# A change to a kernel

A Trainium2 kernel in raw Bass. Each change is traced through the code before it is run; then its result is given, and at the end why.

## The inputs

From the reference program:

~~~python
D_MODEL = 1024
BATCH = 1
SEQ = 512
DEPTH = 2
D_MIX = D_MODEL
D_SGU = D_MIX // 2
SGU_GROUPS = 4
SGU_GROUP_DIM = D_SGU // SGU_GROUPS
CHUNK = 128
D_ATTN = D_MIX - D_SGU
N_HEADS = 4
HEAD_DIM = D_ATTN // N_HEADS // 2
V_HEAD_DIM = 2 * HEAD_DIM
ROT_DIM = HEAD_DIM // 4
ROPE_THETA = 500000.0
Q_BLOCK = 128
D_FF = 2816
CONV_WIDTH = 3
EPS = 1e-6
D_IN = 2 * D_SGU + 3 * D_ATTN
_first_inputs = first_inputs
_narrow_inputs = first_inputs
DEPTH_2 = 1
D_RNN = D_MODEL // 2
RNN_BLOCKS = 8
RNN_BLOCK = D_RNN // RNN_BLOCKS
CONV_WIDTH_2 = 4
LRU_C = 8.0
N_HEADS_2 = 8
HEAD_DIM_2 = 64
N_KV = 2
REP = N_HEADS_2 // N_KV
D_ATT = N_HEADS_2 * HEAD_DIM_2
CMP_LEN = 32
CMP_STRIDE = 16
CMP_HIDDEN = 256
SLC_BLOCK = 64
SLC_TOPK = 16
WINDOW = 512
Q_BLOCK_2 = 64
D_FF_2 = 4 * D_MODEL
NEG = -1e30
FORCED = 1e4
_drawn_inputs = setup_inputs
def setup_inputs(seed=0):
    out = dict(first_inputs(seed))
    for name, value in second_inputs(seed + 1).items():
        if name != "x":
            out[name + "_2"] = value
    return out
def setup_inputs(seed=0):
    import zlib
    import numpy as np
    out = dict(_drawn_inputs(seed))
    spreads = {}
    factors = {'ada_b_2': 4.934,
     'conv_b_2': 7.848,
     'lru_ba_2': 64.0,
     'lru_bx_2': 24.291,
     'cmp_pos_k_2': 8.0,
     'cmp_pos_v_2': 3.628,
     'norm_rnn_out_2': 4.921,
     'norm_att_out_2': 4.714,
     'post_norm_mix_2': 3.405,
     'pre_norm_mlp_2': 3.27,
     'post_norm_mlp_2': 3.619}
    for name, (base, spread) in spreads.items():
        noise = np.random.default_rng([zlib.crc32(name.encode()), seed]).standard_normal(out[name].shape)
        drawn = base * np.exp(spread * noise) if base else spread * noise
        out[name] = __import__('jax').numpy.asarray(drawn.astype(out[name].dtype))
    for name, factor in factors.items():
        out[name] = (out[name] * factor).astype(out[name].dtype)
    return out
~~~

## The kernel

This version passes the check below. Parts that the changes do not touch are left out, as marked.

~~~python
from contextlib import ExitStack
import numpy as np
import concourse.bass as bass
from concourse import mybir
F32 = mybir.dt.float32
F32R = mybir.dt.float32r
I32 = mybir.dt.int32
ALU = mybir.AluOpType
ACT = mybir.ActivationFunctionType
AX = mybir.AxisListType
P = 128
S = 512
NT = S // P
D = 1024
DT = D // P
DEPTH = 2
HALF = D // 2
HT = HALF // P
HEADS = 4
# ... lines 20 to 23 left out
EPS = 1e-6
# ... lines 25 to 28 left out
ROT = 16
# ... lines 30 to 32 left out
LOOK = 3
LO_PARTS = 4
ADA_AT = (4, 5, 6, 8, 10, 11, 12, 13)
SLOPES = [2.0 ** (-8.0 * (h + 1) / HEADS2) for h in range(HEADS2)]
# ... lines 37 to 46 left out
ADA_T = 6 * DT
ADA_W = ADA_T * P // 2
FT = 2 * FF // P
# ... lines 50 to 56 left out
def constants():
    ident = np.eye(P, dtype=np.float32)
    half = ROT // 2
# ... lines 60 to 75 left out
    spread = np.stack([0.125 / np.array(SLOPES[e::2], np.float32) for e in range(2)])
    spread = np.repeat(spread, P // 2, axis=0).astype(np.float32)
    return np.concatenate([ident, rot.T, causal, alibi, alibi_c, invf, seen, slopes, spread], axis=1)
C_ID, C_ROT, C_CAUSAL, C_ALIBI = 0, P, 2 * P, 2 * P + S
# ... lines 80 to 83 left out
C_QSCALE = C_SLOPE + HEADS2
# ... lines 85 to 87 left out
        self.kind, self.quarters, self.g0 = kind, quarters, g0
# ... lines 89 to 94 left out
def plan():
    order, g = {}, 0
    def add(name, kind, quarters):
        nonlocal g
        order[name] = Stripe(kind, quarters, g)
        order[name].index = len(order) - 1
        g += quarters
    for l in range(DEPTH):
        for name, kind in (("vs", "T"), ("u", "F"), ("va", "T")):
# ... lines 104 to 109 left out
        for j in range(1, FG):
            add(("up", l, j), "U", 4)
# ... lines 112 to 114 left out
    add(("kvs",), "F", 4)
    add(("cmp", 0), "C", 4)
    add(("kw",), "W", 3)
# ... lines 118 to 125 stand in the diff
        add(("ff2", j - 1), "D4", 4)
    add(("ff2", FG2 - 1), "D4", 4)
    mixed = {"kvs": ("kvs",), "cmp0": ("cmp", 0), "kw": ("kw",), "cmp1": ("cmp", 1), "g_rnn": ("g_rnn",)}
    first = order["kvs",].g0
    for i, (name, q) in enumerate(MIXED):
# ... lines 131 to 133 left out
def raw_quarter(kind, raw, q):
    if kind == "F":
        return raw[:, :].rearrange("p (k c) -> p k c", k=DT)[:, :, q * P:(q + 1) * P]
    if kind == "Q":
        c = (q % 2) * 256 + (q // 2) * P
        return raw[:, :].rearrange("p (k c) -> p k c", k=DT)[:, :, c:c + P]
    if kind == "W":
        w = (P, P, 24)[q]
        return raw[:, 0:DT * 280].rearrange("p (k c) -> p k c", k=DT)[:, :, q * P:q * P + w]
    if kind in ("T", "C"):
        return raw[:, q * 1024:(q + 1) * 1024]
# ... lines 145 to 150 stand in the diff
    if kind in ("F", "U", "Q"):
        return part[:, slot, :].rearrange("p (k c) -> p k c", k=DT)
    if kind == "W":
        w = (P, P, 24)[q]
# ... lines 155 to 160 stand in the diff
    def __init__(self):
        self.n, self.f, self.use = [0] * 8, [0] * 8, {}
    def take(self, key, bank, quarter=None, counted=True):
        self.use[key] = (bank, self.n[bank], self.f[bank], quarter)
        self.n[bank] += 1
        if quarter is None and counted:
            self.f[bank] += 1
    def turned(self, key, bank):
        self.use[key] = (bank, self.n[bank], self.f[bank], None)
        self.f[bank] += 1
# ... lines 171 to 184 left out
def beside_units():
    beside, ready = {}, {}
    def add(tile, steps):
        k = 0
        for n, count in steps:
            beside[n] = (tile, k, count)
            k += count
        assert k == (DT if tile[0] == "q2" else HT)
        ready[n + 1] = tile
# ... lines 194 to 205 left out
UNITS = attention_units()
NU = len(UNITS)
PV_BEFORE = [sum(1 for x in UNITS[:v] if x[1] != "c") for v in range(NU + 1)]
def bank_plan(st):
# ... lines 210 to 214 left out
    def norm(e, bank=7):
        b.take(("norm", e), 3 if e == ("final",) else bank, counted=False)
        b.take(("rstd", e), bank)
        if e == ("final",):
            b.take(("rstd", ("mix2",)), 5)
# ... lines 220 to 302 left out
    b.take(("q2", 0), 6, st["q2",].g0)
    b.take(("norm", ("rnn",)), 7, counted=False)
# ... lines 305 to 312 stand in the diff
                b.take(("S2", n, m), 2 * (n % 2) + m)
        if 0 <= n - 2 < NU:
            for m in range(2):
                b.turned(("T2", n - 2, m), 4 + m)
        u = n - 3
# ... lines 318 to 329 stand in the diff
        b.n[4 + t] += 2 * FG2
    for m in range(DT):
        b.take(("yT", m), m % 4)
    b.take(("norm", ("post_mlp",)), 4, counted=False)
    return b
def norm_plan():
    out, sq, adds, sums = {}, 0, 0, 0
    def add(e, k):
        nonlocal sq, adds, sums
        out[e] = (len(out), sq, k, adds, sums)
        sums += HEADS if e[0] == "sub" else 1
        sq += k
        if e not in RING:
            adds += k - sums_of(e)
    for l in range(DEPTH):
# ... lines 345 to 357 stand in the diff
        for name, n in (("sgu", HT), ("sub", HEADS), ("act", 2 * FG)):
            out[(name, l)] = k
            k += n
    for name, n in (("mix2", DT), ("cmp", 2), ("rnn", HT), ("att", HT), ("mlp", DT), ("act2", 4 * FG2)):
# ... lines 362 to 365 left out
def build(nc, a):
    STR = plan()
    BK = bank_plan(STR)
    NRM = norm_plan()
    SPL = split_plan()
    stripes = list(STR.values())
    by_quarter = sorted(((st, q) for st in stripes for q in range(st.quarters)), key=lambda x: x[0].at[x[1]])
    with ExitStack() as ctx:
        def sb(name, shape, dt=F32, where=ctx):
            return where.enter_context(nc.sbuf_tensor(name, shape, dt))
        def sem(name):
            return ctx.enter_context(nc.semaphore(name))
        rt = sb("rt", [P, HEADS * NT])
        rstd = sb("rstd", [P, HEADS * NT + 1])
        ms = sb("ms", [P, 2 * NT])
        cpar = sb("cpar", [P, 17])
        small = sb("small", [P, 48])
        fgw = sb("fgw", [P, DT, 2])
        sb("to_tiles", [P, 88])
        raw = [sb(f"raw{i}", [P, 4096]) for i in range(2)]
        w_hi = sb("w_hi", [P, 4, 1024], F32R)
# ... lines 387 to 390 left out
        n_hi = sb("n_hi", [P, DT, S], F32R)
        n_lo = sb("n_lo", [P, DT, S], F32R)
        zb = sb("zb", [P, 4096])
        zc = sb("zc", [P, 2048])
        with ExitStack() as part:
            za = sb("za", [P, 4096], F32, part)
        x_hi = sb("x_hi", [P, 4, S], F32R)
        x_lo = sb("x_lo", [P, 4, S], F32R)
        zy = sb("zy", [P, 4096])
        with ExitStack() as part:
            tb = sb("tb", [P, 3, S], F32, part)
        cb_hi = sb("cb_hi", [P, 16, 64], F32R)
        sb("rest_of_tb", [P, S])
        sq = sb("sq", [P, 2, S])
        ss = sb("ss", [P, 2, S])
        blkw = sb("blkw", [P, 2, HT, P])
        with ExitStack() as part:
            rotF = sb("rotF", [P, 2, S], F32, part)
        cb_lo = sb("cb_lo", [P, 16, 64], F32R)
        zd = sb("zd", [P, 3328])
        cw2 = [sb(f"cw2_{i}", [P, 2, P]) for i in range(2)]
        ones = sb("ones", [P, P])
# ... lines 413 to 416 left out
        banks = ctx.enter_context(nc.psum_tensor("ps", [P, 8 * S], F32))
        ps = [banks[:, i * S:(i + 1) * S] for i in range(8)]
        full = [sem(f"full{i}") for i in range(8)]
        free = [sem(f"free{i}") for i in range(8)]
        landed = [sem(f"landed{i}") for i in range(2)]
        whi_ready, wlo_ready = sem("whi_ready"), sem("wlo_ready")
        quarter_done = sem("quarter_done")
# ... lines 424 to 434 left out
        h_set = sem("h_set")
# ... lines 436 to 438 left out
        rawhi_ready, rawlo_ready = sem("rawhi_ready"), sem("rawlo_ready")
        u_scaled, up_scaled = sem("u_scaled"), sem("up_scaled")
        val_ready, hi_ready, lo_ready = sem("val_ready"), sem("hi_ready"), sem("lo_ready")
        dve_seq = sem("dve_seq")
        act_seq = sem("act_seq")
        vss_ready, vroot_ready, vn_ready, qk_ready = (sem("vss_ready"), sem("vroot_ready"), sem("vn_ready"),
                                                      sem("qk_ready"))
        max_ready, exp_ready, probs_ready, pv_done = (sem("max_ready"), sem("exp_ready"), sem("probs_ready"),
                                                      sem("pv_done"))
        conv_begun, conv_tap, silu_done, par_ready = (sem("conv_begun"), sem("conv_tap"), sem("silu_done"),
                                                      sem("par_ready"))
        xr_begun, gate_set, decay_ready, rootm_ready, rnn_ready, gr_ready = (
            sem("xr_begun"), sem("gate_set"), sem("decay_ready"), sem("rootm_ready"), sem("rnn_ready"),
            sem("gr_ready"))
        sp_abs, sp_ready = sem("sp_abs"), sem("sp_ready")
        sub_root, sub_rstd = sem("sub_root"), sem("sub_rstd")
        y_zero, y_sent = sem("y_zero"), sem("y_sent")
# ... lines 456 to 461 stand in the diff
                e.wait_ge(full[b], f + 1)
            else:
                e.wait_ge(quarter_done, quarter + 1)
            return ps[b]
        def emptied(e, key):
            b, n = BK[key][:2]
            e.wait_ge(free[b], n + 1)
        def freed(key):
            return free[BK[key][0]]
        def tiles(buf, k=4):
            return buf.rearrange("p (t s) -> p t s", t=k)
        ident = const[:, C_ID:C_ID + P]
# ... lines 474 to 512 left out
        mod = more[:, 0:ADA_T]
        gs1, gs2, pg1, pg2 = (more[:, 48 + 8 * i:56 + 8 * i] for i in range(4))
# ... lines 515 to 527 left out
        ghid = tiles(zd[:, 2624:2752], 2)
        hidden = zd[:, 1152:1408]
        rn = [zy[:, i * 512:(i + 1) * 512] for i in range(8)]
        decays, inputs = rn[0:4], rn[4:8]
        roots = [zc[:, 0:512], zd[:, 1408:1920], zd[:, 1920:2432], zd[:, 2752:3264]]
        rb = [zc[:, i * 512:(i + 1) * 512] for i in range(4)]
# ... lines 534 to 539 stand in the diff
        def landed_value(st):
            return 32 * (st.index // 2 + 1)
        def row_view(name):
# ... lines 543 to 550 left out
        def _(sp):
            def room(name):
                i = STR[name].index
                if i >= 2:
                    old = stripes[i - 2]
                    sp.wait_ge(whi_ready, old.end())
# ... lines 557 to 561 left out
            def load_f(name, w):
                slot = room(name)
# ... lines 564 to 566 left out
            def load_qk(l, i):
                slot = room(("qk", l, i))
# ... lines 569 to 571 left out
            def load_out(name, l, k0):
                slot = room((name, l))
# ... lines 574 to 667 left out
            for name, k0 in (("out2r", 0), ("out2", HT)):
                slot = room((name,))
# ... lines 670 to 700 left out
        def _(pool):
            pool.memset(ones[:, :], 1.0).then_inc(ones_set, 1)
            pool.memset(eps, EPS).then_inc(ones_set, 1)
# ... lines 704 to 706 left out
            def lo(g, value, used):
                st, q = by_quarter[g]
                if used is not None:
                    pool.wait_ge(quarter_done, used)
                pool.wait_ge(whi_ready, value)
                parts = (split_quarter(st.kind, w_lo, g % 4, q), raw_quarter(st.kind, raw[st.index % 2], q),
# ... lines 713 to 725 stand in the diff
                        pool.affine_select(out=sguw, in_=sguw, compare_op=ALU.is_ge, fill=0.0, base=0,
                                           pattern=[[0, DEPTH * 4], [-1, P]], channel_multiplier=1)\
# ... lines 728 to 735 left out
        def _(act):
# ... lines 737 to 739 left out
            def hi(g, landed_at, used):
                st, q = by_quarter[g]
# ... lines 742 to 749 left out
            def ensure(upto):
                for g in range(ahead[0], min(upto, len(by_quarter))):
                    first = [first_in[g], 16] if g < 2 else [landed[0], 32]
                    hi(g, first if g < 3 else landed_value(by_quarter[g][0]), g - 3 if g >= 4 else None)
                ahead[0] = max(ahead[0], min(upto, len(by_quarter)))
            def square(e, i, src, ready, scale=1.0):
                _, _, _, adds, sums = NRM[e]
                act.wait_ge(*ready)
                if i < sums_of(e):
                    used = sums + max(i - 1, 0)
                    if used >= 1:
                        act.wait_ge(sums_ready, used)
                    dst = ss[:, i % 2, :]
                else:
                    n = adds + i - sums_of(e)
                    if n >= 2:
                        act.wait_ge(sq_used, n - 1)
                    dst = sq[:, n % 2, :]
                act.activation(dst, src, ACT.Square, scale=scale).then_inc(sq_ready, 1)
            def ring_square(e, f, src, ready):
                act.wait_ge(*ready)
                if f >= 4:
                    act.wait_ge(ring_used, RING[e] + f - 3)
                act.activation(ring[f % 4], src, ACT.Square).then_inc(sq_ready, 1)
# ... lines 774 to 776 left out
            def root(e, width):
                num, sums = NRM[e][0], NRM[e][4]
                n = NT * HEADS if e[0] == "sub" else NT
                b = BK["norm", e][0]
                act.wait_ge(sums_ready, sums + n // NT)
                if num >= 1:
                    act.wait_ge(rstd_ready, num)
                act.activation(rt[:, 0:n], ps[b][:, 0:n], ACT.Sqrt, bias=eps, scale=1.0 / width)\
                    .then_inc(free[b], 1)
            def split_hi(k, src, dst):
                act.wait_ge(val_ready, k + 1)
                act.activation(dst, src, ACT.Copy).then_inc(hi_ready, 1)
            def split_tiles(name, count, at, shift=None):
                for f in range(count):
                    k = SPL[name] + f
                    if shift is None:
                        split_hi(k, tb[:, k % 3, :], n_hi[:, at + f, :])
                    else:
                        act.wait_ge(val_ready, k + 1)
                        act.activation(n_hi[:, at + f, :], tb[:, k % 3, :], ACT.Identity, bias=shift(f))\
                            .then_inc(hi_ready, 1)
# ... lines 798 to 1095 left out
            def turned_out(v):
                _, br, i = UNITS[v]
# ... lines 1098 to 1108 left out
            for n in range(NU + 4):
# ... lines 1110 to 1119 left out
                if n < NU:
                    hp, br, i = UNITS[n]
                    act.wait_ge(max_ready, 32 + n + 1)
                    for m in range(2):
                        slope = SLOPES[2 * hp + m]
                        if br == "c":
                            sc = scores2[n % 3][:, 0, 124 * m:124 * m + 124]
                            act.activation(sc, sc, ACT.Exp, scale=slope).then_inc(exp_ready, 1)
                        else:
                            sc = scores2[n % 3][:, m, 0:(i + 1) * P]
                            c = 2 * (n % 2) + m
                            act.activation(sc, sc, ACT.Exp, bias=nmx[:, c:c + 1], scale=slope,
                                           accum_out=lsum[:, c:c + 1]).then_inc(exp_ready, 1)
                if 0 <= n - 2 < NU and UNITS[n - 2][1] == "c":
                    turned_out(n - 2)
                if n >= 12 and (n - 12) % 9 == 0:
# ... lines 1136 to 1159 stand in the diff
                if not first:
                    act.wait_ge(lo_ready, SPL["act2",] + 4 * j)
                for t in range(4):
                    run_ahead(t)
                    act.wait_ge(quarter_done, STR["ff1", 0].g0 + t + 1 if first else gq + t + 1 + 8 * (j - 1))
                    act.activation(rb[t], ps[t][:, :], ACT.Relu).then_inc(free[t], 1)
                if last:
                    run_ahead(4)
                    run_ahead(5)
                    act.wait_ge(quarter_done, gq + 4 + 8 * (j - 1))
# ... lines 1170 to 1203 left out
        def _(dve):
            chain = [0]
            def link(ins):
                chain[0] += 1
                ins.then_inc(dve_seq, 1)
                dve.wait_ge(dve_seq, chain[0])
            def add_square(e, i):
                _, sq0, _, adds, _ = NRM[e]
                k = sums_of(e)
                if i < k:
                    return
                n = adds + i - k
                dve.wait_ge(sq_ready, sq0 + i + 1)
                if i >= 2 * k:
                    dve.wait_ge(sq_used, n + 1 - k)
                c = i % k
                dve.tensor_tensor(ss[:, c, :], ss[:, c, :], sq[:, n % 2, :], ALU.add).then_inc(sq_used, 1)
            def norm_rstd(e):
                emptied(dve, ("norm", e))
                dve.reciprocal(rstd[:, 0:NT], rt[:, 0:NT]).then_inc(rstd_ready, 1)
                return filled(dve, ("rstd", e))[:, :]
            def rstd_read(e):
                b = BK["rstd", e][0]
                dve.tensor_copy(rstd[:, HEADS * NT:HEADS * NT + 1], ps[b][:, S - 1:S]).then_inc(free[b], 1)
            def split_lo(k, src, hi_, lo_):
                dve.wait_ge(hi_ready, k + 1)
                dve.tensor_tensor(lo_, src, hi_, ALU.subtract).then_inc(lo_ready, 1)
# ... lines 1231 to 1235 left out
                dve.tensor_copy(factor, norm_rstd(e)).then_inc(freed(("rstd", e)), 1)
                emptied(dve, ("rstd", e))
            def norm_split(e, name, count, src, gain, at, shift=None):
                factors = norm_rstd(e) if e != ("mix2",) else filled(dve, ("rstd", e))[:, :]
                def lo_(f):
                    k = SPL[name] + f
                    hi_ = n_hi.bitcast(F32)[:, at + f, :]
                    if shift is None:
                        split_lo(k, tb[:, k % 3, :], hi_, n_lo[:, at + f, :])
                    else:
                        dve.wait_ge(hi_ready, k + 1)
                        dve.scalar_tensor_tensor(n_lo[:, at + f, :], tb[:, k % 3, :], shift(f), hi_,
                                                 ALU.add, ALU.subtract).then_inc(lo_ready, 1)
                for f in range(count):
                    k = SPL[name] + f
                    t = tb[:, k % 3, :]
                    if k >= 3:
                        dve.wait_ge(lo_ready, k - 2)
                    dve.scalar_tensor_tensor(t, src(f), gain(f), factors, ALU.mult, ALU.mult).then_inc(val_ready, 1)
                    if f >= 1:
                        lo_(f - 1)
                rstd_read(e)
                lo_(count - 1)
# ... lines 1259 to 1267 left out
            def angles():
                dve.wait_ge(lam_in, 16 * 8)
                for i in range(2):
                    ins = dve.tensor_tensor(lamp[:, 2 * i:2 * i + 2, :], lamv[:, 4 * i:4 * i + 2, :],
# ... lines 1272 to 1346 left out
            for l in range(DEPTH):
# ... lines 1348 to 1439 left out
                            dve.tensor_tensor_reduce(scores[n % 2][:, m, 0:w], filled(dve, ("S", l, n, m))[:, 0:w],
                                                     causal[:, S - w:S], 1.0, LOWEST, ALU.add, ALU.max,
                                                     mxs[:, c:c + 1]).then_inc(freed(("S", l, n, m)), 1)
# ... lines 1443 to 1553 left out
                def ada_step(k):
# ... lines 1555 to 1558 left out
                    else:
                        dve.wait_ge(ada_used, DT * l + k)
                        ins = dve.scalar_tensor_tensor(ada_sum, ada_w, cpar[:, 16:17], ada_sum, ALU.mult, ALU.add)
# ... lines 1562 to 1603 left out
            for t in range(HT):
                dve.wait_ge(xr_begun, t + 1)
                b = filled(dve, ("x_rnn", t))
                for back in (1, 2, 3):
                    ins = dve.scalar_tensor_tensor(xc[:, t, back:S], b[:, 0:S - back],
# ... lines 1609 to 1649 left out
            for n in range(NU + 4):
# ... lines 1651 to 1654 left out
                    dve.tensor_copy(factor, filled(dve, ("rstd", ("rnn",)))[:, :]).then_inc(freed(("rstd", ("rnn",))), 1)
# ... lines 1656 to 1717 left out
                if 0 <= v < NU and v % 9 == 8:
                    hp = v // 9
                    dve.wait_ge(pv_done, 32 + PV_BEFORE[v + 1])
                    dve.tensor_copy(oT[:, hp, :], ps[6][:, :]).then_inc(freed(("O2", hp)), 1)
                    emptied(dve, ("O2", hp))
                if n >= 13 and (n - 13) % 9 == 0:
# ... lines 1724 to 1749 stand in the diff
            gq = STR["ff1", 1].g0
            def square_steps(j):
                for t in range(4):
                    dve.wait_ge(free[t], n0[t] + j + 1)
                    dve.tensor_tensor(rb[t], rb[t], rb[t], ALU.mult).then_inc(val_ready, 1)
            def ff2_steps(quarter, after=None, tiles_=range(DT)):
                for m in tiles_:
                    if after is not None and m == DT - 2:
                        dve.wait_ge(tile6_done, 2)
                    else:
                        dve.wait_ge(quarter_done, quarter + m // 2 + 1)
                    dve.tensor_tensor(y[:, m, :], y[:, m, :], ps[4 + m % 4][:, :], ALU.add)\
                        .then_inc(free[4 + m % 4], 1)
# ... lines 1763 to 1780 left out
            ff2_steps(gq + 8 * (FG2 - 1), ("post_mlp",))
# ... lines 1782 to 1787 left out
            for t in range(NT):
                for j in range(2):
                    part = out_rows[:, t, j * S:(j + 1) * S]
# ... lines 1791 to 1793 left out
        def _(pe):
            def bank(key):
                b, n = BK[key][:2]
                if n:
                    pe.wait_ge(free[b], n)
                return ps[b]
            def quarter(g):
                pe.wait_ge(whi_ready, g + 1)
                pe.wait_ge(wlo_ready, g + 1)
                return w_hi[:, g % 4, :], w_lo[:, g % 4, :]
            def product(out, l_hi, l_lo, r_hi, r_lo, start, stop):
                pe.matmul(out, l_hi, r_hi, start=start, stop=False)
                pe.matmul(out, l_hi, r_lo, start=False, stop=False)
                return pe.matmul(out, l_lo, r_hi, start=False, stop=stop)
# ... lines 1808 to 1818 left out
            def ring_sums(e, fs, weights):
                out = ps[BK["norm", e][0]]
                width = weights(0).shape[1]
                for f in fs:
                    if f == 0:
                        bank(("norm", e))
                    pe.wait_ge(sq_ready, NRM[e][1] + f + 1)
                    for t in range(NT):
                        last = pe.matmul(out[:, t * width:(t + 1) * width], ring[f % 4][:, t * P:(t + 1) * P], weights(f),
                                         start=(f == 0 and t == 0), stop=(f == DT - 1 and t == NT - 1))
                    last.then_inc(ring_used if f < DT - 1 else sums_ready, 1)
            def spread(e, c0=0, norm=None):
                pe.wait_ge(rstd_ready, NRM[norm or e][0] + 1)
                out = bank(("rstd", e))
                for t in range(NT):
                    last = pe.transpose(out[:, t * P:(t + 1) * P], rstd[:, c0 + t:c0 + t + 1].to_broadcast([P, P]), ident)
                last.then_inc(full[BK["rstd", e][0]], 1)
            def norm_sum(e):
                norm_sums(e)
                spread(e)
# ... lines 1839 to 1939 left out
            for l in range(DEPTH):
# ... lines 1941 to 2064 left out
                parts = [quarter(g0), quarter(g0 + 1)]
                outs = [bank(("outa", l, m)) for m in range(4)]
                for k in range(HT):
                    pe.wait_ge(lo_ready, SPL["sub", l] + k + 1)
                    for m in range(4):
                        wh, wl = parts[m // 2]
# ... lines 2071 to 2073 left out
                        if k == HT - 1:
                            last.then_inc(quarter_done if m % 2 else full[BK["outa", l, m][0]], 1)
                    if k == 0:
                        head_sums(HEADS - 1)
                    if k == 1:
                        pe.wait_ge(rstd_ready, NRM["sub", l][0] + 1)
                        spread_head(HEADS - 1)
# ... lines 2081 to 2087 stand in the diff
                        pe.wait_ge(wlo_ready, g + t + 1 + turn)
                        pe.wait_ge(free[t], n0[t] + j)
                    def one(t, k):
                        wh, wl = w_hi[:, (g + t) % 4, :], w_lo[:, (g + t) % 4, :]
                        last = product(ps[t][:, :], wh[:, k * P:(k + 1) * P], wl[:, k * P:(k + 1) * P],
                                       n_hi[:, k, :], n_lo[:, k, :], k == 0, k == DT - 1)
                        if k == DT - 1:
                            last.then_inc(quarter_done, 1)
                    if split is not None:
                        ready(0)
                        ready(1)
                        for k in range(DT):
# ... lines 2100 to 2105 stand in the diff
                        for k in range(DT):
                            pe.wait_ge(rawlo_ready, RAW[raw] + k + 1)
                            one(0, k)
                            one(1, k)
                            if k == 5:
                                norm_sums(raw)
# ... lines 2112 to 2117 left out
                def down(g, j, turn, kn, split, beside=None, x_h=x_hi, x_l=x_lo, slot=0):
                    pe.wait_ge(lo_ready, split + kn * j + kn)
                    for q in range(4):
                        pe.wait_ge(whi_ready, g + q + 1 + turn)
                        pe.wait_ge(wlo_ready, g + q + 1 + turn)
                        wh, wl = w_hi[:, (g + q) % 4, :], w_lo[:, (g + q) % 4, :]
# ... lines 2124 to 2236 left out
            def query_products(t, first, count):
                wh, wl = quarter(STR["q2",].g0 + t)
                if first == 0:
                    bank(("q2", t))
                out = ps[BK["q2", t][0]]
                for k in range(first, first + count):
                    last = product(out[:, :], wh[:, k * P:(k + 1) * P], wl[:, k * P:(k + 1) * P],
# ... lines 2244 to 2260 stand in the diff
            norm_sums(("rnn",))
            query_products(0, 7, 1)
            block_results(1)
            def beside_products(n):
                if n not in BESIDE:
                    return
                (name, t), first, count = BESIDE[n]
                if name == "q2":
                    query_products(t, first, count)
# ... lines 2270 to 2276 stand in the diff
                if n == 0:
                    beside_products(n)
# ... lines 2279 to 2321 left out
                if 0 <= v < NU and UNITS[v][1] != "c":
# ... lines 2323 to 2334 left out
                    for kt in range(i + 1):
                        for m in range(2):
                            last = pe.matmul(outs[m], v2[0 if br == "s" else 1][:, kt, 64 * g:64 * g + 64],
# ... lines 2338 to 2368 stand in the diff
            up(gq, FG2 - 1)
            down(gq + 4, FG2 - 2, 8 * (FG2 - 2), 4, SPL["act2",])
            def rows_of_y(first, end):
                for m in range(first, end):
                    pe.wait_ge(y_scaled, m + 1)
                    to_rows(("yT", m), y[:, m, :])
# ... lines 2375 to 2400 left out
~~~

## The check

Each version is built for the chip and then run in the instruction-level simulator with its race detector on. The run must end, and the outputs must be finite and agree with the reference within bounds. A version can fail by a data race, a semaphore race, a deadlock, NaN or inf, wrong values, a read of memory that it has not written, or a refusal by the build. The simulator fills memory that was never written with NaN and refuses most reads of bytes that still belong to an earlier tile.

## Change 1, to the kernel above

~~~diff
--- before.py
+++ after.py
@@ -118,8 +118,8 @@
     add(("cmp", 1), "C", 4)
     add(("g_rnn",), "F", 4)
     add(("q2",), "F", 4)
-    add(("out2r",), "D4", 4)
-    add(("out2",), "D4", 4)
+    add(("out2r",), "H", 4)
+    add(("out2",), "H", 4)
     add(("ff1", 0), "F", 4)
     for j in range(1, FG2):
         add(("ff1", j), "F", 4)
@@ -145,6 +145,9 @@
     if kind == "U":
         v = raw[:, :].rearrange("p (h k c) -> p h k c", h=2, k=DT)
         return v[:, q % 2, :, (q // 2) * P:(q // 2 + 1) * P]
+    if kind == "H":
+        v = raw[:, :].rearrange("p (k c) -> p k c", k=4)
+        return v[:, 2 * (q % 2):2 * (q % 2) + 2, (q // 2) * S:(q // 2 + 1) * S]
     k = int(kind[1])
     return raw[:, 0:k * D].rearrange("p (k c) -> p k c", k=k)[:, :, q * 256:(q + 1) * 256]
 def split_quarter(kind, part, slot, q):
@@ -155,6 +158,8 @@
         return part[:, slot, 0:DT * w].rearrange("p (k c) -> p k c", k=DT)
     if kind in ("T", "C"):
         return part[:, slot, :]
+    if kind == "H":
+        return part[:, slot, :].rearrange("p (k c) -> p k c", k=2)
     k = int(kind[1])
     return part[:, slot, 0:k * 256].rearrange("p (k c) -> p k c", k=k)
 class Banks:
@@ -305,8 +310,8 @@
     b.take(("rstd", ("rnn",)), 6)
     for t in range(1, 4):
         b.take(("q2", t), 7, st["q2",].g0 + t)
-    for m in range(DT):
-        b.take(("out2r", m), 7, st["out2r",].g0 + m // 2 if m % 2 else None)
+    for i in range(2 * NT):
+        b.take(("out2r", i), 7, st["out2r",].g0 + 2 * (i // NT) + 1 if i % NT == NT - 1 else None)
     for n in range(NU + 4):
         if n < NU:
             for m in range(2):
@@ -318,12 +323,16 @@
         if 0 <= u < NU and u % 9 == 1:
             b.take(("O2", u // 9), 6, counted=False)
     norm(("att",), 6)
-    for m in range(DT):
-        b.take(("out2", m), m % 6, st["out2",].g0 + m // 2 if m % 2 else None)
-    norm(("post_mix",))
-    for f in range(DT):
-        b.take(("hT", f), f % 4)
-    norm(("mlp",), 6)
+    for half in range(2):
+        b.take(("pg1_row", half), half)
+    for t in range(NT):
+        b.take(("out2", 0, t), t, st["out2",].g0 + 1 if t == NT - 1 else None)
+    for f, k in enumerate((4, 5, 7, 4, 5, 7, 4, 5)):
+        b.take(("hT", f), k)
+    for t, k in enumerate((6, 7, 4, 5)):
+        b.take(("out2", 1, t), k, st["out2",].g0 + 3 if t == NT - 1 else None)
+    for f, k in enumerate((6, 7, 4, 2, 3, 5, 7, 4)):
+        b.turned(("hN", f), k)
     b.ffn2 = list(b.n)
     for t in range(4):
         b.n[t] += FG2
@@ -345,13 +354,13 @@
         add(("attn", l), DT)
         add(("sub", l), HEADS)
         add(("ffn", l), DT)
-    for e, k in ((("final",), DT), (("rnn",), HT), (("att",), HT), (("post_mix",), DT),
-                 (("mlp",), DT), (("post_mlp",), DT)):
+    for e, k in ((("final",), DT), (("rnn",), HT), (("att",), HT), (("post_mlp",), DT)):
         add(e, k)
     return out
 def sums_of(e):
     return HEADS if e[0] == "sub" else 1
-RING = {("final",): 0, ("mlp",): DT - 1}
+RING = {("final",): 0}
+GAINED = [(0, 0), (1, 0), (2, 0), (0, 1), (3, 0), (1, 1), (2, 1), (3, 1)]
 def split_plan():
     out, k = {}, 0
     for l in range(DEPTH):
@@ -456,6 +465,9 @@
         y_scaled, out_set = sem("y_scaled"), sem("out_set")
         turn_out = sem("turn_out")
         tile6_done = sem("tile6_done")
+        y_squared, y_eps, y_root, y_gained = sem("y_squared"), sem("y_eps"), sem("y_root"), sem("y_gained")
+        rows_set, h_squared, h_eps, h_root = sem("rows_set"), sem("h_squared"), sem("h_eps"), sem("h_root")
+        diag_ready = sem("diag_ready")
         def filled(e, key):
             b, _, f, quarter = BK[key]
             if quarter is None:
@@ -534,6 +546,12 @@
         y = tiles(zy[:, :], DT)
         y_rnn = [n_f32[:, m // HT, HT + m % HT, :] for m in range(DT)]
         out_rows = tiles(zb[:, :])
+        y_token = [[zy[:, t * D + half * S:t * D + half * S + S] for half in range(2)] for t in range(NT)]
+        y_gain = [[za[:, t * D + half * S:t * D + half * S + S] for half in range(2)] for t in range(NT)]
+        pg1_row = [rotF[:, half, :] for half in range(2)]
+        ysum, hsum = tiles(small[:, 12:20], 2), tiles(small[:, 20:28], 2)
+        diag = tiles(ss[:, 0, :])
+        squared = [sq[:, 0, :], sq[:, 1, :]] + [zd[:, i * S:(i + 1) * S] for i in range(6)]
         y_rows = tiles(raw[(STR["ff2", FG2 - 1].index + 1) % 2][:, :])
         def ffn_h(l, f):
             return free[4 + f % 4], BK.ffn[l][4 + f % 4] + 2 * (FG - 1) + f // 4 + 1
@@ -713,13 +731,26 @@
                          split_quarter(st.kind, w_hi.bitcast(F32), g % 4, q))
                 n = parts[0].shape[1]
                 count = min(n, LO_PARTS)
-                for i in range(count):
-                    c = slice(i * n // count, (i + 1) * n // count)
-                    last = pool.tensor_tensor(parts[0][:, c], parts[1][:, c], parts[2][:, c], ALU.subtract)
+                for i in range(LO_PARTS if st.kind == "H" else count):
+                    if st.kind == "H":
+                        c = (i // 2, slice(i % 2 * 256, i % 2 * 256 + 256))
+                        part = [v[:, c[0], c[1]] for v in parts]
+                    else:
+                        c = slice(i * n // count, (i + 1) * n // count)
+                        part = [v[:, c] for v in parts]
+                    last = pool.tensor_tensor(part[0], part[1], part[2], ALU.subtract)
                 last.then_inc(wlo_ready, 1)
+            def row_gains():
+                for half in range(2):
+                    emptied(pool, ("pg1_row", half))
+                for t, half in GAINED:
+                    emptied(pool, ("out2", half, t))
+                    pool.tensor_tensor(y_gain[t][half], y_token[t][half], pg1_row[half], ALU.mult).then_inc(y_gained, 1)
             done = 0
             for first, groups in [(STR["up", l, 1].g0, FG) for l in range(DEPTH)] + [(STR["ff1", 1].g0, FG2)]:
                 for g in range(done, first):
+                    if g == STR["ff1", 0].g0:
+                        row_gains()
                     lo(g, g + 1, g - 3 if g >= 4 else None)
                     if g == 3:
                         pool.wait_ge(sguw_in, 16)
@@ -1136,24 +1167,64 @@
                     f = (n - 12) // 9
                     square(("att",), f, oT[:, f, :], (freed(("O2", f)), BK["O2", f][1] + 1))
             rnn_part(DT - 2)
+            for half in range(2):
+                act.activation(pg1_row[half], filled(act, ("pg1_row", half))[:, :], ACT.Copy)\
+                    .then_inc(freed(("pg1_row", half)), 1)
             root(("att",), HALF)
             rnn_part(DT - 1)
-            split_tiles(("att",), HT, 0)
-            for m in range(DT):
-                ensure(STR["out2",].g0 + m // 2 + LOOK + 1)
-                square(("post_mix",), m, y[:, m, :], (freed(("out2", m)), BK["out2", m][1] + 1))
-            root(("post_mix",), D)
-            ensure(STR["ff1", 0].g0 + 4)
             def to_rows(rows_, key, f):
                 act.activation(rows_[:, :, f * P:(f + 1) * P], tiles(filled(act, key)), ACT.Copy).then_inc(freed(key), 1)
+            for f in range(HT):
+                k = SPL["att",] + f
+                split_hi(k, tb[:, k % 3, :], n_hi[:, f, :])
+                if f == 1:
+                    ensure(STR["out2",].g0 + 4)
+                if f:
+                    to_rows(out_rows, ("hT", f - 1), f - 1)
+            for f in range(HT - 1, DT):
+                to_rows(out_rows, ("hT", f), f)
+            def y_square(t, half):
+                emptied(act, ("out2", half, t))
+                act.activation(squared[NT * half + t], y_token[t][half], ACT.Square, scale=D ** -0.5,
+                               accum_out=ysum[:, half, t:t + 1]).then_inc(y_squared, 1)
+            def y_rows_root(t):
+                act.wait_ge(y_eps, 1)
+                act.wait_ge(y_squared, NT + t + 1)
+                act.activation(rt[:, t:t + 1], ysum[:, 1, t:t + 1], ACT.Sqrt, bias=ms[:, t:t + 1]).then_inc(y_root, 1)
+            def h_squares(t):
+                for half in range(2):
+                    act.wait_ge(rows_set, 2 * t + half + 1)
+                    act.activation(squared[2 * t + half], out_rows[:, t, half * S:half * S + S], ACT.Square, scale=D ** -0.5,
+                                   accum_out=hsum[:, half, t:t + 1]).then_inc(h_squared, 1)
+                act.wait_ge(h_eps, t + 1)
+                act.wait_ge(h_squared, 2 * t + 2)
+                act.activation(rt[:, NT + t:NT + t + 1], hsum[:, 1, t:t + 1], ACT.Sqrt, bias=ms[:, NT + t:NT + t + 1])\
+                    .then_inc(h_root, 1)
+            for t in range(NT):
+                y_square(t, 0)
+            ensure(STR["ff1", 0].g0 + 1)
+            y_square(0, 1)
+            y_rows_root(0)
+            ensure(STR["ff1", 0].g0 + 2)
+            y_square(1, 1)
+            y_rows_root(1)
+            h_squares(0)
+            y_square(2, 1)
+            y_rows_root(2)
+            h_squares(1)
+            y_square(3, 1)
+            y_rows_root(3)
+            h_squares(2)
+            h_squares(3)
             for f in range(DT):
-                ring_square(("mlp",), f, h[:, f, :], (h_set, DT + f + 1))
-                if f >= 2:
-                    to_rows(out_rows, ("hT", f - 2), f - 2)
-            root(("mlp",), D)
-            for f in range(DT - 2, DT):
-                to_rows(out_rows, ("hT", f), f)
-            split_tiles(("mlp",), DT, 0, lambda f: mod[:, 24 + f:25 + f])
+                k = SPL["mlp",] + f
+                shift, gain = mod[:, 24 + f:25 + f], gs2[:, f:f + 1]
+                b = filled(act, ("hN", f))
+                act.activation(n_hi[:, f, :], b[:, :], ACT.Identity, bias=shift, scale=gain).then_inc(hi_ready, 1)
+                act.wait_ge(lo_ready, k - 2)
+                act.activation(tb[:, k % 3, :], b[:, :], ACT.Identity, bias=shift, scale=gain).then_inc(val_ready, 1)
+                if f in (1, 3):
+                    ensure(STR["ff1", 0].g0 + 3 + f // 2)
             n0 = BK.ffn2
             gq = STR["ff1", 1].g0
             def ff1_steps(j, first, run_ahead, last=False):
@@ -1724,26 +1795,48 @@
                     add_square(("att",), (n - 13) // 9)
             add_square(("att",), HT - 1)
             norm_split(("att",), ("att",), HT, lambda f: oT[:, f, :], lambda f: col("norm_att_out_2", f), 0)
-            for m in range(DT):
-                emptied(dve, ("out2r", m))
-                dve.tensor_tensor(y[:, m, :], y_rnn[m], filled(dve, ("out2", m))[:, :], ALU.add)\
-                    .then_inc(freed(("out2", m)), 1)
-                if m:
-                    add_square(("post_mix",), m - 1)
-            add_square(("post_mix",), DT - 1)
-            for m in range(4, DT):
-                emptied(dve, ("out2", m))
-            def add_normed(e, gain):
-                factors = norm_rstd(e)
-                for f in range(DT):
-                    link(dve.scalar_tensor_tensor(y[:, f, :], y[:, f, :], gain[:, f:f + 1], factors,
-                                                  ALU.mult, ALU.mult))
-                    dve.tensor_tensor(h[:, f, :], h[:, f, :], y[:, f, :], ALU.add).then_inc(h_set, 1)
-                rstd_read(e)
-            add_normed(("post_mix",), pg1)
-            dve.wait_ge(h_set, 2 * DT)
-            norm_split(("mlp",), ("mlp",), DT, lambda f: h[:, f, :], lambda f: gs2[:, f:f + 1], 0,
-                       lambda f: mod[:, 24 + f:25 + f])
+            def y_add(t, half):
+                emptied(dve, ("out2r", half * NT + t))
+                dve.tensor_tensor(y_token[t][half], y_rnn[half * NT + t], filled(dve, ("out2", half, t))[:, :], ALU.add)\
+                    .then_inc(freed(("out2", half, t)), 1)
+            def new_rows(t):
+                dve.wait_ge(y_root, t + 1)
+                link(dve.reciprocal(rstd[:, t:t + 1], rt[:, t:t + 1]))
+                for half in range(2):
+                    if t == 0:
+                        for f in range(HT * half, HT * half + HT):
+                            emptied(dve, ("hT", f))
+                    dve.wait_ge(y_gained, GAINED.index((t, half)) + 1)
+                    part = out_rows[:, t, half * S:half * S + S]
+                    dve.scalar_tensor_tensor(part, y_gain[t][half], rstd[:, t:t + 1], part, ALU.mult, ALU.add)\
+                        .then_inc(rows_set, 1)
+                dve.wait_ge(h_squared, 2 * t + 1)
+                dve.tensor_scalar(ms[:, NT + t:NT + t + 1], hsum[:, 0, t:t + 1], EPS, None, ALU.add).then_inc(h_eps, 1)
+            def row_factor(t):
+                dve.wait_ge(h_root, t + 1)
+                link(dve.reciprocal(rstd[:, NT + t:NT + t + 1], rt[:, NT + t:NT + t + 1]))
+                dve.tensor_scalar(diag[:, t, :], ident, rstd[:, NT + t:NT + t + 1], None, ALU.mult)\
+                    .then_inc(diag_ready, 1)
+            for t in range(NT):
+                y_add(t, 0)
+            y_add(0, 1)
+            dve.wait_ge(y_squared, NT)
+            dve.tensor_scalar(ms[:, 0:NT], ysum[:, 0, :], EPS, None, ALU.add).then_inc(y_eps, 1)
+            y_add(1, 1)
+            new_rows(0)
+            y_add(2, 1)
+            new_rows(1)
+            row_factor(0)
+            y_add(3, 1)
+            new_rows(2)
+            row_factor(1)
+            new_rows(3)
+            row_factor(2)
+            row_factor(3)
+            for f in range(DT):
+                k = SPL["mlp",] + f
+                dve.wait_ge(val_ready, k + 1)
+                split_lo(k, tb[:, k % 3, :], n_hi.bitcast(F32)[:, f, :], n_lo[:, f, :])
             dve.memset(zy[:, :], 0.0).then_inc(y_zero, 1)
             dve.wait_ge(y_zero, 1)
             n0 = BK.ffn2
@@ -2081,7 +2174,7 @@
                 for m in range(4, DT):
                     out_tile("outa", m, n_hi[:, HT:DT, :], n_lo[:, HT:DT, :])
                 n0 = BK.ffn[l]
-                def up(g, j, split=None, raw=None):
+                def up(g, j, split=None, raw=None, beside=None):
                     turn = 8 * (j - 1) if split is None and raw is None else 0
                     def ready(t):
                         pe.wait_ge(whi_ready, g + t + 1 + turn)
@@ -2100,6 +2193,8 @@
                             pe.wait_ge(lo_ready, split + k + 1)
                             one(0, k)
                             one(1, k)
+                            if beside is not None:
+                                beside(k)
                     if raw is not None:
                         ready(0)
                         ready(1)
@@ -2244,17 +2339,31 @@
                                    n_hi[:, k, :], n_lo[:, k, :], k == 0, k == DT - 1)
                 if first + count == DT:
                     last.then_inc(quarter_done, 1)
-            def out_products(name, m, first, count):
-                wh, wl = quarter(STR[name,].g0 + m // 2)
+            def row_products(name, key, half, t, first, count):
                 if first == 0:
-                    bank((name, m))
-                out = ps[BK[name, m][0]]
+                    bank(key)
+                out = ps[BK[key][0]]
                 for k in range(first, first + count):
-                    c = k * 256 + m % 2 * P
-                    last = product(out[:, :], wh[:, c:c + P], wl[:, c:c + P], n_hi[:, k, :], n_lo[:, k, :],
-                                   k == 0, k == HT - 1)
+                    wh, wl = quarter(STR[name,].g0 + 2 * half + k // 2)
+                    c = k % 2 * S
+                    last = product(out[:, :], n_hi[:, k, t * P:(t + 1) * P], n_lo[:, k, t * P:(t + 1) * P],
+                                   wh[:, c:c + S], wl[:, c:c + S], k == 0, k == HT - 1)
                 if first + count == HT:
-                    last.then_inc(quarter_done if m % 2 else full[BK[name, m][0]], 1)
+                    if t == NT - 1:
+                        last.then_inc(quarter_done, 2)
+                    else:
+                        last.then_inc(full[BK[key][0]], 1)
+            def to_rows(key, src):
+                out = bank(key)
+                for t in range(NT):
+                    last = pe.transpose(out[:, t * P:(t + 1) * P], src[:, t * P:(t + 1) * P], ident)
+                last.then_inc(full[BK[key][0]], 1)
+            def gain_row(half):
+                out = bank(("pg1_row", half))
+                for i in range(4):
+                    f = 4 * half + i
+                    last = pe.transpose(out[:, i * P:(i + 1) * P], pg1[:, f:f + 1].to_broadcast([P, P]), ident)
+                last.then_inc(full[BK["pg1_row", half][0]], 1)
             query_products(0, 0, 3)
             block_turn(1)
             query_products(0, 3, 4)
@@ -2270,7 +2379,7 @@
                     return
                 if t == 0 and first == 0:
                     pe.wait_ge(lo_ready, SPL["rnn",] + HT)
-                out_products("out2r", t, first, count)
+                row_products("out2r", ("out2r", t), t // NT, t % NT, first, count)
             for key in (("kvs", 2), ("kw",), ("vsel", "rows"), ("vwin", "rows"), ("cout", 0)):
                 emptied(pe, key)
             for n in range(NU + 4):
@@ -2338,31 +2447,54 @@
                                              pT2[PV_BEFORE[v] % 2][:, m, kt * P:(kt + 1) * P],
                                              start=False, stop=(br == "w" and kt == i))
                     last.then_inc(pv_done, 1)
-            out_products("out2r", DT - 2, 0, HT)
+            def rnn_products(i):
+                row_products("out2r", ("out2r", i), i // NT, i % NT, 0, HT)
+            def h_rows(f):
+                to_rows(("hT", f), h[:, f, :])
+            for half in range(2):
+                gain_row(half)
+            rnn_products(DT - 2)
             norm_sums(("att",))
-            out_products("out2r", DT - 1, 0, HT)
+            rnn_products(DT - 1)
             spread(("att",))
+            pe.wait_ge(h_set, DT)
+            for f in range(HT - 1):
+                h_rows(f)
             for k in range(HT):
                 pe.wait_ge(lo_ready, SPL["att",] + k + 1)
-                for m in range(HT):
-                    out_products("out2", m, k, 1)
-            for m in range(HT, DT):
-                out_products("out2", m, 0, HT)
-            norm_sum(("post_mix",))
-            def to_rows(key, src):
-                out = bank(key)
                 for t in range(NT):
-                    last = pe.transpose(out[:, t * P:(t + 1) * P], src[:, t * P:(t + 1) * P], ident)
-                last.then_inc(full[BK[key][0]], 1)
-            for f in range(DT):
-                ring_sums(("mlp",), range(f, f + 1), lambda f: ones[:, 0:1])
-                if f:
-                    to_rows(("hT", f - 1), h[:, f - 1, :])
-            to_rows(("hT", DT - 1), h[:, DT - 1, :])
-            spread(("mlp",))
+                    row_products("out2", ("out2", 0, t), 0, t, k, 1)
+                h_rows(HT - 1 + k)
+            row_products("out2", ("out2", 1, 0), 1, 0, 0, HT)
+            h_rows(DT - 1)
+            for t in range(1, NT):
+                row_products("out2", ("out2", 1, t), 1, t, 0, HT)
+            def scaled_columns(t, f):
+                out = bank(("hN", f)) if t == 0 else ps[BK["hN", f][0]]
+                last = pe.matmul(out[:, t * P:(t + 1) * P], out_rows[:, t, f * P:(f + 1) * P], diag[:, t, :],
+                                 start=True, stop=True)
+                if t == NT - 1:
+                    last.then_inc(full[BK["hN", f][0]], 1)
+            def streamed_first(count):
+                g = STR["ff1", 0].g0
+                pe.wait_ge(whi_ready, g + 1)
+                pe.wait_ge(free[0], BK.ffn2[0])
+                for _ in range(count):
+                    pe.matmul(ps[0][:, :], w_hi[:, g % 4, 0:P], w_hi[:, g % 4, 0:S], start=True, stop=True)
+            streamed_first(8)
+            for t in range(NT):
+                if t == NT - 1:
+                    streamed_first(4)
+                pe.wait_ge(diag_ready, t + 1)
+                for f in range(DT - 2):
+                    scaled_columns(t, f)
+            def last_columns(k):
+                if k in (1, 2):
+                    for t in range(NT):
+                        scaled_columns(t, DT - 3 + k)
             n0 = BK.ffn2
             gq = STR["ff1", 1].g0
-            up(STR["ff1", 0].g0, 0, SPL["mlp",])
+            up(STR["ff1", 0].g0, 0, SPL["mlp",], beside=last_columns)
             with pe.Fori(1, FG2 - 1) as j:
                 up(gq, j)
                 down(gq + 4, j - 1, 8 * (j - 1), 4, SPL["act2",])
~~~

### Trace

**Step 1. Hunks.**
- plan: `out2r`, `out2` change kind D4 to H.
- raw_quarter/split_quarter: H view [P,2,512].
- bank_plan: out2r i in bank 7; pg1_row in 0,1; out2 half 0 in 0-3; hT in 4,5,7,4,5,7,4,5; out2 half 1 in 6,7,4,5; hN turned in 6,7,4,2,3,5,7,4.
- norm_plan/RING: post_mix and mlp dropped; GAINED added.
- Nine semaphores; views on zy, za, rotF, small, ss, sq, zd.
- Pool: H split, `row_gains`.
- ACT: pg1 copy, early `to_rows`, y and h squares, hN split.
- DVE: y_add, new_rows, row_factor, split_lo.
- PE: row_products, gain_row, h_rows, scaled_columns, streamed_first, `beside`.

**Step 2. Weight layout.** Quarter q takes k = 2(q%2)..+1 and columns 512(q//2)..+511. The product uses quarter `2 * half + k // 2` and `c = k % 2 * S`: k=0 gives quarter 0, c 0; k=3 half 1 gives quarter 3, c 512. These agree. The Pool split covers (0,0:256), (0,256:512), (1,0:256), (1,256:512), so all 1024 elements. The product n[:,k,token].T @ w gives [token, feature], 512 fp32 in one bank.

**Step 3. quarter_done.** Does adding 2 break a wait? out2r tile 3 lifts it to g0+2, and its `filled` wait is g0+2(0)+1+1 = g0+2. Tile 7 gives g0+4. out2 (0,3) and (1,3) give the same pattern. A slot is released later than before, never earlier. The loop's `ensure` calls and `rnn_part` are left out; whether one needs g0+1 before tile 3 cannot be seen. After the loop, ACT's `ensure(out2.g0+4)` needs out2r.g0+4, present since rnn_part(7) has read tile 7. `ensure(ff1.g0+1)` and `+2` need out2.g0+1 and +2, met by (0,3). Quarters ff1+2 and +3 need out2.g0+3 and +4, met by (1,3).

**Step 4. Banks 4, 5, 7 at the tail.** PE puts hT0,1,2 in 4,5,7, then after k=0 hT3 in 4. This needs to_rows(0), which ACT does at f=1 after an ensure that does not need hT3. hT4 and hT5 follow to_rows(1), (2) at f=2, 3. hT6 after k=3 needs to_rows(3), the first of the following loop. hT7 needs to_rows(4). out2 (1,1), (1,2), (1,3) need hT5, hT6, hT7 emptied. ACT empties all of them before its first y_square, so no cycle. out2(1,0) in bank 6 waits for the att rstd_read.

**Step 5. hN banks.** `turned` raises f but not n, and hN is never freed. What protects reuse? hN6 goes to bank 7 over hN1 at k=1, after `pe.wait_ge(lo_ready, split + k + 1)` = SPL+2. That lo waited val_ready of f=1, whose ACT copy was the second read of hN1. hN7 over hN2 in bank 4 comes at k=2, after SPL+3. hN3, hN4 sit in banks 2, 3; ff1 t=2,3 start after lo_ready SPL+8. ACT needs only hN0..5 before k=1 and 2 happen, so there is no circular wait.

**Step 6. Split order.** ACT writes n_hi, waits `lo_ready` k-2, writes tb[k%3]. DVE waits val k+1 and hi k+1. The slot's old reader is k-3, covered. n_hi[:,4:8] and n_lo[:,4:8] held y_rnn, whose last read y_add(3,1) precedes diag 3. Only hN0..5 precede `up`, and all of them need diag 3.

**Step 7. Row norms.** (x/32)^2 summed over 1024 is the mean. `ysum` half 1 plus bias half 0 + EPS is rooted, the reciprocal follows, and `link` orders rstd before its use as scalar, as the Trainium skill's VectorE page asks of a same-engine read-after-write. Pool supplies y*pg1, with pg1 turned so that column iP+j holds pg1[j, 4half+i]. out_rows becomes h + rstd*y*pg1, then diag scales tokens and turns rows to features. gs2 and shift are per partition there. The arithmetic matches the old path.

**Step 8. Cross waits, by hand.** DVE: y_add (0..3,0), (0,1), eps, (1,1), new_rows(0). ACT: four squares, (0,1), root 0, (1,1), root 1, h_squares(0). new_rows(0) needs y_gained 1 and 4; Pool's fourth is (0,1). Its tail needs h_squared 1, from ACT after rows_set 1. Middle: new_rows(1) needs y_root 2 and gained 2, 6, the sixth being (1,1). new_rows(2) needs gained 7 = (2,1). Last: new_rows(3) needs 8 and y_root 4, h_squares(3) needs rows_set 7, 8, then row_factor(3) gives diag 4. Pool delays lo(ff1.g0) until gained 8, and nothing in that chain needs that lo; `streamed_first` reads only w_hi.

**Step 9. Scratch reuse.** squared[0..1] gets h_squares(0) after y_squared ≥ 5; squared[4..7] after y_squared ≥ 8 through root 3. diag in ss[:,0] follows PE's att sums. y_gain in za covers x_hi/x_lo, next written after ff1. PE reads of rotF's alias cb_lo lie in the compression work, before the loop's end. zy is cleared after squares and gained 8. small[12:28] and pg1's writer are in left-out declarations.

**Step 10. Early out_rows.** ACT now writes zb while DVE still reads oT in norm_split(att). Could they overlap? oT's declaration is left out. Other attention readers of zb on PE precede hT0 in queue order, and PE matmuls complete in order. DVE's earlier reads precede rstd_ready, which `spread` waits for. No printed line places oT in zb.

**Step 11. Counts removed.** RING mlp, post_mix and mlp sums, sq_used and rstd_ready vanish from plan and engines alike. h_set now stops at DT, and PE waits DT; no printed waiter needs 2*DT. streamed_first writes bank 0 after free[0] reaches ffn2[0], which includes out2(0,0), and `start` at k=0 overwrites it.

**Step 12. Forecast.** Every printed chain closes. The riskiest new access is hN6 and hN7 written over banks just read, closed by the lo_ready wait before `beside(k)`. Residual risks are an unseen `ensure` in the attention loop against the coarser quarter_done, and the place of oT. A pass is the likelier result.

Verdict before the run: it passes the check (chance of passing: 70 in 100).

### Result

The version passed the check.

## Why change 1 passed

A near version failed with a data race:

~~~text
PsumBankConflict: PSUM bank conflict (core 0): Activation READ(ps) and the earlier DVE READ(ps) both use PSUM bank 6, partitions 0-31, and nothing orders them: the earlier instruction is DVE instruction #1628 and engine Activation is only synchronized with DVE instructions through #1627.
[cut]
~~~

From that version to this one:

~~~diff
--- before.py
+++ after.py
@@ -1222,7 +1222,6 @@
                 b = filled(act, ("hN", f))
                 act.activation(n_hi[:, f, :], b[:, :], ACT.Identity, bias=shift, scale=gain).then_inc(hi_ready, 1)
-                if f:
-                    act.wait_ge(lo_ready, k - 2)
-                    act.activation(tb[:, k % 3, :], b[:, :], ACT.Identity, bias=shift, scale=gain).then_inc(val_ready, 1)
+                act.wait_ge(lo_ready, k - 2)
+                act.activation(tb[:, k % 3, :], b[:, :], ACT.Identity, bias=shift, scale=gain).then_inc(val_ready, 1)
                 if f in (1, 3):
                     ensure(STR["ff1", 0].g0 + 3 + f // 2)
@@ -1837,8 +1836,4 @@
             for f in range(DT):
                 k = SPL["mlp",] + f
-                if f == 0:
-                    dve.wait_ge(lo_ready, k - 2)
-                    dve.tensor_scalar(tb[:, k % 3, :], filled(dve, ("hN", f))[:, :], gs2[:, f:f + 1],
-                                      mod[:, 24 + f:25 + f], ALU.mult, ALU.add).then_inc(val_ready, 1)
                 dve.wait_ge(val_ready, k + 1)
                 split_lo(k, tb[:, k % 3, :], n_hi.bitcast(F32)[:, f, :], n_lo[:, f, :])
~~~

Each `hN` bank now has a single reading engine. ACT reads it twice through `b`, once into `n_hi` and once into `tb`. DVE only waits `val_ready` and runs `split_lo` on SBUF. ACT alone then raises the count: `val_ready`.

In the near version tile 0 had two readers. `hN` 0 sits in bank 6. ACT read it for `n_hi`, and DVE read it with `tensor_scalar` into `tb`. Both started from the same `full` count, and nothing ordered one read after the other. The message names that kind of pair: Activation READ and an earlier DVE READ of bank 6, with ACT synchronized only through #1627 while the DVE read is #1628. The ids are not printed beside the code, but the DVE read of `hN` 0 is the only bank 6 read that the differing lines take from DVE and give to ACT.

The rule comes from the message and from the Trainium skill's PSUM page: two engines may not access one bank and quadrant at once, read against read included. The page reports a hardware error and wrong data for colliding readers.

Bank reuse holds as well. `hN` 6 enters bank 7 only after `pe.wait_ge(lo_ready, split + k + 1)` at k = 1, which follows both ACT reads of `hN` 1.

The trace in hindsight. The forecast was right. Steps 5 and 6 carry it: they place both reads of each `hN` tile on ACT and recount the reuse of banks 7 and 4. They treat only PE overwriting a bank, and never ask whether a second engine reads the same bank, which is where the near version failed. Steps 3, 9 and 10 lean on left-out lines: the `ensure` calls in the attention loop, the other use of `small[12:28]`, and the place of `oT`. The pass settles these doubts for the simulator only.

To carry over. When a change splits the reads of one PSUM tile between ACT and DVE, look for a wait between the two reads themselves; a shared `full` count orders each after PE but not against the other.
